# A change to a kernel

A Trainium2 kernel in raw Bass. Each change is traced through the code before it is run; then its result is given, and at the end why.

## The inputs

From the reference program:

~~~python
D_MODEL = 1024
BATCH = 1
SEQ = 512
DEPTH = 1
MEM_LEN = 256
A_HEADS = 8
A_HEAD_DIM = 64
A_WIDTH = A_HEADS * A_HEAD_DIM
MOBA_BLOCK = 256
MOBA_TOPK = 3
Q_BLOCK = 128
G_HEADS = 4
G_WIDTH = D_MODEL - A_WIDTH
G_HEAD_V = G_WIDTH // G_HEADS
G_KEY_WIDTH = G_WIDTH // 2
G_HEAD_K = G_KEY_WIDTH // G_HEADS
G_GATE_RANK = 16
G_GATE_NORM = 16.0
G_CHUNK = 64
MIX_WIDTH = A_WIDTH + G_WIDTH
IN_SPLITS = (A_WIDTH, A_WIDTH, A_WIDTH, G_KEY_WIDTH, G_KEY_WIDTH, G_WIDTH, G_GATE_RANK, G_WIDTH)
IN_COLS = 3 * A_WIDTH + 2 * G_KEY_WIDTH + G_WIDTH + G_GATE_RANK + G_WIDTH
X_HEADS = 4
X_HEAD_DIM = D_MODEL // X_HEADS
D_FF = 4 * D_MODEL
RP_BUCKETS = 32
RP_MAX_DIST = 128
EPS = 1e-6
GMLP_WIDTH = 512
GMLP_GROUPS = 4
GMLP_GROUP_DIM = GMLP_WIDTH // GMLP_GROUPS
CHUNK = 128
ATTN_PATTERNS = ((128, 1), (512, 4), (2048, 16))
N_ATTN_GROUPS = len(ATTN_PATTERNS)
HEADS_PER_GROUP = 4
HEAD_DIM = 128
ATTN_GROUP_WIDTH = HEADS_PER_GROUP * HEAD_DIM
ROPE_DIM = HEAD_DIM // 4
def setup_inputs(seed=0):
    out = dict(first_inputs(seed))
    for name, value in second_inputs(seed + 1).items():
        if name != "x":
            out[name + "_2"] = value
    return out
def setup_inputs(seed=0):
    import zlib
    import numpy as np
    out = dict(_drawn_inputs(seed))
    spreads = {}
    factors = {'norm_xattn': 8.0,
     'norm_mem': 6.001,
     'b_gate_2': 8.0,
     'ln_v_bias_2': 5.854,
     'norm_mlp': 3.855}
    for name, (base, spread) in spreads.items():
        noise = np.random.default_rng([zlib.crc32(name.encode()), seed]).standard_normal(out[name].shape)
        drawn = base * np.exp(spread * noise) if base else spread * noise
        out[name] = __import__('jax').numpy.asarray(drawn.astype(out[name].dtype))
    for name, factor in factors.items():
        out[name] = (out[name] * factor).astype(out[name].dtype)
    return out
~~~

## The kernel

This version passes the check below. Parts that the changes do not touch are left out, as marked.

~~~python
import math
from contextlib import ExitStack
from itertools import chain
import numpy as np
import concourse.bass as bass
from concourse import mybir
F32 = mybir.dt.float32
F32R = mybir.dt.float32r
I32 = mybir.dt.int32
ACT = mybir.ActivationFunctionType
ALU = mybir.AluOpType
AX = mybir.AxisListType
P = 128
T = 512
TT = T // P
D = 1024
KC = D // P
M = 256
MT = M // P
A_HEADS, A_DIM = 8, 64
G_HEADS, G_DK, G_DV, G_RANK = 4, 64, 128, 16
G_NORM = 16.0
X_HEADS, X_DIM = 4, 256
FF = 4096
# ... lines 25 to 27 left out
RADIUS = 64
# ... lines 29 to 33 left out
LEVELS = (64, 32, 16, 8, 4, 2, 1)
# ... lines 35 to 44 left out
NCOLS = _at
# ... lines 46 to 50 left out
def stream_groups():
# ... lines 52 to 60 left out
    for p in range(PATTERNS):
        out += [("w_in_2", 0, D, 1024 + (PATTERNS * n + p) * width, 512) for n in range(3)]
    out += [("w_in_2", 0, D, 512 * n, 512) for n in (1, 0)]
    out += [("w_in_2", 0, D, 1024 + 3 * PATTERNS * width + 512 * n, 512) for n in range(4)]
    out += [("w_branch_a_2", 0, 512, 0, D), ("w_branch_b_2", 0, 512, 0, D)]
    out += [("w_out_2", 0, D, 512 * n, 512) for n in range(2)]
    out += mlp("w_up_2", "w_down_2")
    return out
GROUPS = stream_groups()
# ... lines 70 to 76 stand in the diff
    def __init__(self, n, slot, source, load):
        self.n, self.slot, self.source, self.load = n, slot, source, load
class Step:
# ... lines 80 to 86 stand in the diff
        self.rows, self.half, self.bank, self.blk, self.mid = rows, half, bank, blk, mid
        self.first, self.splits = first, splits
        self.ready, self.qk_ready, self.after = ready, qk_ready, after
        self.tiles, self.gains, self.chunks, self.row, self.row_n = tiles, gains, chunks, row, row_n
        self.of = of
        self.fused = fused
        self.units, self.tiles_free, self.held = units, tiles_free, held
        self.roped, self.packed, self.rstd, self.xn, self.hi, self.xrows, self.smax, self.merged = (
            roped, packed, rstd, xn, hi, xrows, smax, merged)
# ... lines 96 to 101 stand in the diff
class Schedule:
    def __init__(self):
        self.items, self.body, self.open = [], None, []
        self.fills, self.counts = [0] * 8, {}
# ... lines 106 to 121 left out
    def count(self, name, n):
        c = [self.counts.get(name, 0), 0]
        self.counts[name] = c[0] + n
        if self.body is not None:
            self.open.append((c, ("count", name)))
        return c
    def add(self, kind, banks=(), counts=(), **more):
        fields = dict(more)
        for name, n in dict(counts).items():
            fields[name] = self.count(name, n)
        st = Step(kind, list(banks), [self.fill(b) for b in banks], **fields)
        (self.items if self.body is None else self.body).append(st)
        return st
# ... lines 135 to 147 left out
    def units_of(self, g):
        out, first = [], self.n_units
# ... lines 150 to 177 left out
        elif kind in UNITS:
# ... lines 179 to 182 left out
        self.before = (list(self.fills), dict(self.counts), self.group, self.n_units, self.n_raw, self.n_down)
        self.again = [u.slot for u in self.coming]
    def end_loop(self):
        fills, counts, group, n_units, n_raw, n_down = self.before
# ... lines 187 to 212 left out
    def gemm(self, *args, **more):
        for _ in self.bank_steps(*args, **more):
            pass
    def bank_steps(self, out, major, src, rows=KC, banks=4, halves=1, ready=None, blk=0, mid=None, dst=None, p=None,
             after=None, fused=False, pairs=False, by_tile=False, halved=None, of=None, in_parts=False, banks_at=None):
# ... lines 218 to 224 left out
        steps = halves * banks
        free = [] if g == 0 else [(b, self.fills_of(b)) for b in ((3, 5) if pairs else (self.last_bank,))]
        for i in range(steps):
# ... lines 228 to 231 left out
            splits_lo = None
            if by_tile:
                self.early_free = free
                splits = [self.split_of(u, free) for u in (self.coming[0:2] if i == 0 else [])]
                splits_lo = splits[0:1]
            elif out == "mix" and blk == 1:
                self.early_free = free
                splits = [self.split_of(u, free) for u in (self.coming[0:2] if i == 0 else [])]
            elif in_parts:
                self.early_free, splits = free, []
            elif halved:
                splits = [self.split_of(u, free) for u in (self.coming if i == 0 else [])]
            elif out == "kx":
                self.early_free, splits = free, []
            elif out == "va":
                self.early_free = free
                splits = [self.split_of(u, free) for u in (self.coming[i:i + 1] if i < 2 else [])]
            elif pairs:
                at_step = {0: self.coming[0:4], 2: self.coming[4:6], 3: self.coming[6:7]}.get(i, [])
                when = [("tile", self.count("tile_done", 0), (2 if i == 3 else 0) + j) for j in range(2)]
                splits = [self.split_of(u, free if i == 0 else [when[j]]) for j, u in enumerate(at_step)]
            else:
                at_step = [u for j, u in enumerate(self.coming) if (0 if fused else j * steps // 4) == i]
                splits = [self.split_of(u, free) for u in at_step]
            counts = {"up": {"sq": 1}, "mix": {"yg": 1}, "merge": {"hi": 1, "merged": 1}, "rope": {"packed": 1}, "vx": {"hi": 1}}.get(out, {})
            together_at = (i % 2 == 1) if pairs else i == steps - 1
            halves_ready = halved if i == steps - 1 else None
            st = self.add("gemm", [bank], counts, out=out, major=major, src=src, rows=rows, half=half,
                          first=(b == 0), splits=splits, splits_lo=splits_lo, units=[self.placed(u) for u in self.mine],
                          ready=ready if i == (1 if pairs else steps - 1 if fused else 0) else None, bank=bank, nth=b, halved=halves_ready, blk=blk, mid=mid, dst=dst, p=p,
                          after=after, part=self.count("lo_a", 0))
# ... lines 263 to 269 left out
            elif fused or pairs:
# ... lines 271 to 275 left out
                if pairs and i == 3:
                    st.tiles_free = (0, 1, 2)
                    self.count("tile_done", 3)
            if i == steps - 1:
                self.last_bank = bank
            yield st
    def ahead(self, steps):
        out, self.items = self.items, []
        for _ in steps:
# ... lines 285 to 291 stand in the diff
        self.coming = self.units_of(g + 1)
        if self.body is not None and self.group == self.before[2] + 4:
            for u, slot in zip(self.coming, self.again):
                u.slot = slot
# ... lines 296 to 303 stand in the diff
            splits = []
            for u in self.coming:
                after = place.get(u.slot, -1)
# ... lines 307 to 313 stand in the diff
    value, growth = count
    if turn is None or growth == 0:
# ... lines 316 to 321 stand in the diff
OWN = [(i, i) for i in range(TT)]
SCORES = (3, 4, 5, 6, 7)
# ... lines 324 to 327 left out
def make_schedule():
# ... lines 329 to 331 left out
    def go(steps, n):
        for _ in range(n):
            next(steps, None)
    def scale_rms(src, tt, at_):
        if at_ == "evac":
            at_ = ready()
        return s.add("scale_rms", src=src, n=tt, ready=at_)
    def scale_by(src, tt):
        st = s.add("scale", counts={"rstd": 1, "xn": 1}, src=src, n=tt)
# ... lines 341 to 345 left out
    def transposed(tiles, gains, dst, src, of=None):
        chunks = [4, 5, 6, 7, 0, 1, 2, 3] if src == "mix" else list(range(KC))
        st = s.add("turn", range(KC), {"hi": KC}, tiles=tiles, gains=gains, dst=dst, src=src, chunks=chunks,
                   ready=all_out() if src == "mix" else None, of=of)
        return [(chunks.index(c), st.fill[chunks.index(c)], 1) for c in range(KC)]
    def norm(gain, dst, tiles=TT, of=None):
        return transposed(tiles, [gain] * KC, dst, s.scaled, of)
    def square(mode, tt, half, st, row_n):
        made = s.count(("xg_first", "xg_last")[half], 1)
        s.gained[mode, tt] = made[0]
        sq = s.add("square", counts={"sq_sum": 1}, mode=mode, n=tt, half=half, row_n=row_n, made=made, ready=[(st.bank, st.fill[0], 1)])
# ... lines 357 to 361 left out
    def moments(mode, tt, yg=None):
        st = s.add("moments", (), {"rstd": 1}, mode=mode, n=tt, yg=yg, mean=s.added["mix" if mode == "mix" else (mode, tt)])
        s.rstd_at[mode, tt] = st.rstd[0]
    def apply(mode, tt):
        counts = {"final": {"xn": 1}, "mix": {"xrows": 2}, "last": {}}[mode]
        from_psum = mode == "mix"
        st = s.add("apply", (), counts, mode=mode, n=tt, rstd=[s.rstd_at[mode, tt], 0],
                   made=None if from_psum else [s.gained[mode, tt], 0], ready=s.gained[mode, tt] if from_psum else None)
        s.applied[tt] = st.xrows
        s.scaled_at[tt] = st.xn
    def again(tt):
        made = [s.counts.get("sq_sum", 0), 0]
        guard(("again", tt), ("sq_sum", made), (tt, tt + 1), EPS)
        st = s.add("again", (), {"rstd": 1, "sq_sum": 2}, n=tt, xrows=s.applied[tt], mean=s.added["again", tt])
        s.rstd_at["again", tt] = st.rstd[0]
    def gain(tt):
        st = s.add("gain", (), {"xn": 2}, n=tt, rstd=[s.rstd_at["again", tt], 0])
# ... lines 379 to 381 left out
        st = s.add("turn2", (b, b + 1), mode=mode, n=tt, xn=s.scaled_at[tt])
        s.turned[tt] = st
        return filled_by(st)
    def turned(tt, sides=(0, 1), lowered_too=True):
# ... lines 386 to 389 left out
    def lowered(tt, sides=(0, 1)):
        for g in sides:
            s.add("lowered", n=tt, half=g, of=s.turned[tt], made=s.turned[tt, g].hi)
    def tile_by_tile(steps, work):
        for tt in range(TT):
            go(steps, 1)
            work(tt)
    def ready():
        return [(b, s.fills_of(b), 0) for b in range(4)]
    def all_out():
        return [(b, s.fills_of(b), 0) for b in range(8)]
# ... lines 401 to 408 stand in the diff
        sums = s.count("sum_a", 4)
        s.add("parts", held=s.count("lo_a", 7), sum_a=sums, sq=s.count("sq", 0), dst=dst)
        up()
        down(first=True)
        up()
        down()
        s.begin_loop((CHUNKS - 4) // 2)
        for _ in range(2):
# ... lines 417 to 430 stand in the diff
    s.add("start", n=0, splits=[s.split_of(u, []) for u in s.coming[0:1]])
    act_ready = norm("norm_mix", "act", of="opening")
    s.add("start", n=1, splits=[s.split_of(u, []) for u in s.coming[1:4]])
    s.gemm("glaqk", "T", "act", ready=act_ready, fused=True)
# ... lines 435 to 437 left out
    steps = s.bank_steps("vg", "tok", "act")
# ... lines 439 to 441 left out
    last = len(LEVELS)
    s.levels = {last: s.add("level", SIDE, n=last, qk_ready=qk_ready)}
    go(steps, 4)
    steps = chain(s.bank_steps("rg", "tok", "act"), s.bank_steps("qa", "T", "act"), s.bank_steps("ka", "T", "act"),
                  s.bank_steps("va", "tok", "act", banks_at=(0, 1, 2, 0)))
# ... lines 447 to 458 left out
    for tt in range(MT):
# ... lines 460 to 473 left out
        st = s.add("mem_turn", banks, {"hi": len(chunks)}, chunks=chunks, xn=s.scaled)
# ... lines 475 to 485 left out
    steps = chain(s.bank_steps("kx", "T", "memT", ready=mem_ready, blk=0, banks_at=(0, 1, 0, 1)),
                  s.bank_steps("kx", "T", "memT", blk=1, banks_at=(0, 1, 0, 1)),
                  s.bank_steps("vx", "tok", "memT", banks=2, blk=0), s.bank_steps("vx", "tok", "memT", banks=2, blk=1))
    for p in range(1, A_HEADS // 2):
# ... lines 490 to 502 left out
        else:
            go(steps, 1)
            first = s.items.pop()
# ... lines 506 to 517 left out
    st = s.add("og_turn", (4, 5, 6, 7), {"hi": 4})
# ... lines 519 to 525 left out
    steps = s.bank_steps("qx", "T", "act", ready=act_ready, blk=0)
# ... lines 527 to 530 left out
    steps = s.bank_steps("qx", "T", "act", blk=1)
# ... lines 532 to 541 left out
    xo = s.ahead(s.bank_steps("add", "tok", "mid", dst="x", blk=0, in_parts=True))
# ... lines 543 to 557 left out
    tile_by_tile(s.bank_steps("add", "tok", "mid", dst="x", blk=1), lambda tt: scale("x", tt, "evac"))
# ... lines 559 to 561 left out
    roped = [None]
    def project(p, halved=None, of=None):
        for dst in ("q", "k"):
            yield from s.bank_steps("rope", "T", "act", halved=halved if dst == "q" else None, of=of, dst=dst, p=p, after=roped[0])
            roped[0] = s.add("rope", counts={"roped": 1, "packed": 0}, dst=dst, p=p).roped
    def first_end(steps):
        turned_at = [None] * TT
        for tt in range(TT):
# ... lines 570 to 585 left out
        of = []
        s.add("half", of=of, ready=turned_at[0] + turned_at[1], banks_of=(0, 3))
        lowered(2)
        apply("final", 3)
        turned_at[3] = turn2("final", 3)
        turned(3)
        s.add("half", of=of, ready=[], banks_of=(3, 4))
        s.add("row2", counts={"rstd": 1, "xrows": TT}, made=[s.gained["final", 0], 0])
# ... lines 594 to 600 stand in the diff
        v_ready, mine = ready(), roped[0]
        qk_banks = lambda h: (4, 5) if p == 0 else (4 + h % 2,)
        t_banks = (4, 5) if p == 0 else (6,)
        steps = project(p + 1) if p + 1 < PATTERNS else s.bank_steps("v", "tok", "act")
        qk = s.add("bt_qk", qk_banks(0), {"smax": 1}, h=0, p=p, roped=mine)
        for h in range(B_HEADS):
            go(steps, 1)
            t = s.add("bt_t", t_banks, h=h, p=p, ready=filled_by(qk))
# ... lines 609 to 628 left out
    steps = s.bank_steps("gate", "T", "act", blk=0)
    go(steps, 4)
    s.add("ybsum", ready=attended)
    steps = s.bank_steps("gate", "T", "act", blk=1)
# ... lines 633 to 645 left out
    first = list(s.bank_steps("mix", "tok", "act", ready=merged_ready, blk=0))
    guard("mix", ("sq_mix", first[-1].yg), (4, 8), EPS)
    steps, turned_at = s.bank_steps("mix", "tok", "act", blk=1), []
    for tt in range(TT):
        st = next(steps)
# ... lines 651 to 666 left out
    of = []
# ... lines 668 to 671 left out
    s.add("park", ready=all_out()[4:])
    s.gemm("up", "T", "act", pairs=True, halved=turned_at[2] + turned_at[3], of=of)
    def second_end(steps):
        for tt in range(TT):
            square("last", tt, 0, next(steps), 5)
            if tt >= 1:
                apply("last", tt - 1)
            square("last", tt, 1, next(steps), 5)
# ... lines 680 to 686 stand in the diff
    with ExitStack() as ctx:
        def sem(name):
            return ctx.enter_context(nc.semaphore(name))
        slab_bytes = 212800 + 8 * 1024
        base = -(-nc.sbuf_base // 64) * 64
        ctx.enter_context(nc.sbuf_tensor("slab", [P, slab_bytes], mybir.dt.uint8, align_bytes=64))
        top = [0]
        KB = 1024
        region = {}
# ... lines 696 to 707 left out
        act_hi = place("act_hi", "act", [KC, T], F32R)
        act_lo = place("act_lo", "act", [KC, T], F32R, 16 * KB)
# ... lines 710 to 713 left out
        def const(name, shape, dtype=F32, rows=P):
            n = int(np.prod(shape)) * 4
            t = nc.alloc_sbuf_tensor_at(name, [rows] + shape, dtype, offset=base + region["const"] + cat[0])
# ... lines 717 to 720 left out
        cols = const("cols", [NCOLS])
# ... lines 722 to 725 left out
        rstd = const("rstd", [16])
        phase = cat[0]
# ... lines 728 to 734 left out
        nmax = const("nmax", [A_HEADS, TT])
# ... lines 736 to 791 left out
        sq = place("sq", "v", [4, T])
        s1, s2, s3, s4 = (place(name, "u", [2, 2 * P], skip=2 * n * KB) for n, name in enumerate(("s1", "s2", "s3", "s4")))
        a_hi = place("a_hi", "mid", [7, 2, 2 * P], F32R)
        a_lo = place("a_lo", "mid", [7, 2, 2 * P], F32R, 14 * KB)
        t2 = place("t2", "mid", [WORDS], skip=28 * KB)
# ... lines 797 to 802 stand in the diff
        sums = {dst: place(f"sums_{dst}", where, [4, 2, 512]) for dst, where in (("x", "y"), ("y", "x"))}
        sums_of = {dst: {f"q{n}": sums[dst][:, k] for k, n in enumerate((1, 6, 5, 7))} for dst in "xy"}
# ... lines 805 to 826 left out
        psum = ctx.enter_context(nc.psum_tensor("banks", [P, 8, 512], F32))
# ... lines 828 to 830 left out
        x_dram = nc.dram_tensor("x_dram", [P, TT * D], F32).ap()
# ... lines 832 to 842 left out
        fold_made, parked, x_again = sem("fold_made"), sem("parked"), sem("x_again")
        sq_made = sem("sq_made")
        hi_a, lo_a, sum_a = sem("hi_a"), sem("lo_a"), sem("sum_a")
# ... lines 846 to 858 left out
        smax, shares_made, row_scored = sem("smax"), sem("shares_made"), sem("row_scored")
# ... lines 860 to 863 left out
        packed, roped = sem("packed"), sem("roped")
# ... lines 865 to 871 left out
        merged = sem("merged")
        stored = sem("stored")
# ... lines 874 to 877 left out
        sq_mix, sq_sum, mean_made = sem("sq_mix"), sem("sq_sum"), sem("mean_made")
# ... lines 879 to 896 left out
        def wait_ready(eng, ready, turn):
            for b, count, plus in ready:
                wait(eng, bank_free[b], at(count, turn, plus))
# ... lines 900 to 918 left out
        def block_sums(eng, st, turn):
            eng.wait_ge(sq_made, at(st.sq, turn))
            wait(eng, lo_a, at(st.held, turn))
            eng.tensor_tensor(s1[:], sq[:, 0:2, low_], sq[:, 2:4, low_], ALU.add).then_inc(sum_a, 1)
            eng.wait_ge(sum_a, at(st.sum_a, turn, 1))
            eng.tensor_tensor(s3[:], sq[:, 0:2, top_], sq[:, 0:2, low_], ALU.subtract).then_inc(sum_a, 1)
            eng.tensor_tensor(s2[:], s1[:], sq[:, 0:2, top_], ALU.subtract).then_inc(sum_a, 1)
            eng.wait_ge(sum_a, at(st.sum_a, turn, 3))
            eng.tensor_tensor(s4[:], sq[:, 2:4, top_], s2[:], ALU.subtract).then_inc(sum_a, 1)
# ... lines 928 to 933 stand in the diff
            if st.out == "kx":
                return kx[:, 4 * st.blk + b, :], psum[:, st.bank, 0:M], 1.0, b in (1, 2)
# ... lines 936 to 954 left out
        def _(sp):
# ... lines 956 to 971 left out
            while n < len(s.loads):
# ... lines 973 to 984 left out
                if s.loads[n][0] == "raw" and turns > 2:
                    with sp.Fori(0, turns) as turn:
# ... lines 987 to 991 left out
                    n += 1
            for tt in range(TT):
# ... lines 994 to 1000 stand in the diff
            def product(out_ap, lhs, rhs, start, stop):
                pe.matmul(out_ap, lhs[0], rhs[0], start=start, stop=False)
# ... lines 1003 to 1008 left out
            def begin(bank, count, turn):
                wait(pe, bank_free[bank], at(count, turn))
            def gemm(st, turn):
                if st.fused is None:
                    return
                if st.halved is not None:
                    half_of(st.fused, 1, st.halved, turn)
                    return
                if not st.fused:
                    begin(st.bank, st.fill[0], turn)
                if st.after == "yb" and st.half == 0 and st.bank == 0:
                    pe.wait_ge(yb_split, 1)
                for k in range(st.rows):
                    tile = k // 2 + st.half * (st.rows // 2)
                    if (st.first or st.fused) and k % 2 == 0:
                        pe.wait_ge(lo_w, at(st.units[tile][0], turn, 1))
                    if st.rows == 4 and st.out == "add" and st.first and st.half == 0 and k == 0:
                        pe.wait_ge(lo_a, at(st.part, turn))
                    if st.ready is not None:
                        wait_ready(pe, st.ready[k:k + 1], turn)
                    for one in st.fused or (st,):
                        if st.fused and k == 0:
                            begin(one.bank, one.fill[0], turn)
                        mm = contract(one, k, tile)
                        if k == st.rows - 1:
                            mm.then_inc(bank_done[one.bank], 1)
                    if k % 2 == 1 and tile in st.tiles_free:
                        mm.then_inc(tile_done, 1)
# ... lines 1037 to 1359 left out
        def _(act):
            step = [0]
            def then(ins):
                step[0] += 1
                ins.then_inc(act_step, 1)
                act.wait_ge(act_step, step[0])
# ... lines 1366 to 1386 left out
            def gemm(st, turn):
# ... lines 1388 to 1437 left out
                elif st.out == "merge":
                    act.wait_ge(merged, at(st.merged, turn, 1))
                    act.activation(act_hi[:, 4 * st.half + b, :], gate[st.half][:, b, :], ACT.Copy).then_inc(hi_made, 1)
            def handle(st, turn):
                k = st.kind
                if k == "start":
                    split(st, turn)
                    if st.n == 1:
                        act.wait_ge(glr_in, 16)
                        act.wait_ge(pad_made, 2)
                        act.activation(g_both[:, :, 0:G_RANK], g_raw[:], ACT.Copy).then_inc(glr_hi, 1)
                        act.activation(g_both[:, :, 2 * G_RANK:3 * G_RANK], g_raw[:], ACT.Copy).then_inc(glr_hi, 1)
                elif k == "gemm":
# ... lines 1451 to 1456 stand in the diff
                            b, count = st.of[j]
                            act.wait_ge(bank_done[b], at(count, turn))
                            part_hi(st, j, turn)
# ... lines 1460 to 1470 stand in the diff
                    act.wait_ge(sq_made, at(st.sq, turn))
                    for j in range(7):
# ... lines 1473 to 1488 left out
                elif k == "square":
                    tt, part = st.n, slice(512 * st.half, 512 * st.half + 512)
                    halves = [sumsq[:, 4 + tt:5 + tt], sumsq[:, 8 + tt:9 + tt]]
# ... lines 1492 to 1501 left out
                elif k == "moments":
# ... lines 1503 to 1507 left out
                    first = one(sumsq, 4)
                    if st.mode == "final":
                        first = one(sumsq, 12)
# ... lines 1511 to 1516 left out
                elif k == "again":
                    tt = st.n
                    halves = [sumsq[:, tt:tt + 1], sumsq[:, 12 + tt:13 + tt]]
# ... lines 1520 to 1555 left out
                elif k == "farprep":
                    act.wait_ge(cum_made, 2)
                    then(act.activation(q_far[:], cum[:], ACT.Exp, scale=1.0 / G_NORM))
                    last = cum[:].rearrange("q c (t n) -> q c t n", t=TT)[:, :, :, P - 1]
# ... lines 1560 to 1653 left out
                elif k == "ybsplit":
                    act.wait_ge(yb_sum, 1)
                    wait_ready(act, st.ready, turn)
                    act.activation(mid_hi[1][:], u_b[0][:], ACT.Copy).then_inc(hi_made, 1)
# ... lines 1658 to 1661 left out
        def _(dve):
            step = [0]
            def then(ins):
                step[0] += 1
                ins.then_inc(dve_step, 1)
                dve.wait_ge(dve_step, step[0])
            def split(st, turn):
                for n, slot, kind, raw, load, free in st.splits_lo:
                    split_waits(dve, free, turn)
# ... lines 1671 to 1698 stand in the diff
                if plain is not None and not plain[3]:
                    filled()
                    dve.tensor_scalar(plain[0], plain[1], plain[2], None, ALU.mult).then_inc(bank_free[b], 1)
                elif st.out == "vx":
                    part = slice(512 * st.blk, 512 * st.blk + 512)
                    dve.wait_ge(hi_made, at(st.hi, turn, 1))
                    dve.tensor_tensor(vx_lo[:, b, part], psum[:, b, :], vx_hi[:, b, part], ALU.subtract).then_inc(bank_free[b], 1)
                elif st.out == "rg":
                    dve.wait_ge(sig_made, b + 1)
                    dve.tensor_tensor(sg[:, b, :], psum[:, b, :], sg[:, b, :], ALU.mult).then_inc(bank_free[b], 1)
                elif st.out == "add":
                    filled()
                    dst = {"x": x, "y": y}[st.dst]
# ... lines 1712 to 1717 stand in the diff
                    dve.wait_ge(bank_free[b], at(st.fill[0], turn, 1))
                    dve.tensor_tensor(sq[:, b, :], sq[:, b, :], sq[:, b, :], ALU.mult).then_inc(sq_made, 1)
                    if st.nth == TT - 1:
                        split(st, turn)
                elif st.out == "rope":
                    dve.wait_ge(packed, at(st.packed, turn, 1))
                    dve.tensor_copy(per_pattern(qk_b[st.dst][st.p][:, b, :], st.p), natural(psum[:, b, :], st.p)).then_inc(bank_free[b], 1)
                elif st.out == "mix":
                    dve.wait_ge(row_in, 16 * 4)
                    dve.wait_ge(sq_mix, at(st.yg, turn, 1))
                    cols_of = slice(512 * st.blk, 512 * st.blk + 512)
                    dve.tensor_tensor(h_tok[:, st.nth, cols_of], psum[:, b, :], row[:, cols_of], ALU.mult).then_inc(bank_free[b], 1)
                elif st.out == "bra":
                    filled()
                    g = gate[st.half][:, b, :]
                    dve.tensor_tensor(g, psum[:, b, :], g, ALU.mult).then_inc(bank_free[b], 1)
                elif st.out == "merge":
# ... lines 1735 to 1737 left out
                    dve.tensor_tensor(ga, ga, gb, ALU.add).then_inc(merged, 1)
                    split(st, turn)
                    if (st.half, b) == (1, TT - 1):
                        dve.wait_ge(hi_made, at(st.hi, turn, 1))
                        dve.tensor_tensor(act_lo[:, 4 + b, :], ga, act_hi[:, 4 + b, :], ALU.subtract).then_inc(bank_free[b], 1)
            def handle(st, turn):
                k = st.kind
                if k == "start":
                    split(st, turn)
                    if st.n == 1:
                        dve.wait_ge(glr_hi, 2)
                        for n in range(2):
                            hi, lo = (slice(k * G_RANK, k * G_RANK + G_RANK) for k in (2 * n, 2 * n + 1))
                            dve.tensor_tensor(g_both[:, :, lo], g_raw[:], g_both[:, :, hi], ALU.subtract).then_inc(glr_lo, 1)
                elif k == "gemm":
# ... lines 1753 to 1758 stand in the diff
                        dve.wait_ge(bank_done[b], at(st.fill[t], turn, 1))
                        kept = INTO[st.n] in sums_of[st.dst]
                        if kept:
                            part = sums_of[st.dst][INTO[st.n]][:, t, :]
                        else:
                            rows, cols = INTO[st.n]
                            part = dst[:, 2 * rows + t, 512 * cols:512 * cols + 512]
# ... lines 1766 to 1787 left out
                elif k == "apply":
                    tt, xg = st.n, gained[st.mode]
                    r = rstd[:, tt:tt + 1]
                    dve.wait_ge(rstd_made, at(st.rstd, turn, 1))
                    if st.mode == "mix":
                        wait_ready(dve, st.ready, turn)
                    else:
                        dve.wait_ge(xg_first, at(st.made, turn, 1))
                    if st.mode == "final":
                        dve.wait_ge(row2_in, 16)
                        dve.scalar_tensor_tensor(h_tok[:, tt, :], xg[:, tt, :], r, row2[:], ALU.mult, ALU.mult).then_inc(xn_made, 1)
                    elif st.mode == "mix":
                        dve.wait_ge(x_rows, TT)
                        for half in range(2):
                            part = slice(512 * half, 512 * half + 512)
                            dve.scalar_tensor_tensor(x[:, tt, part], xg[:, tt, part], r, x[:, tt, part], ALU.mult, ALU.add
                                                     ).then_inc(x_rows, 1)
                        dve.wait_ge(x_rows, at(st.xrows, turn, 2))
                    else:
# ... lines 1807 to 1813 stand in the diff
                    dve.wait_ge({"sq_sum": sq_sum, "sq_mix": sq_mix}[signal], at(count, turn, 1))
                    mean = sumsq[:, st.chunks[0]:st.chunks[1]]
                    dve.tensor_scalar(mean, mean, st.half, None, ALU.add).then_inc(mean_made, 1)
                elif k == "gain":
                    tt = st.n
                    dve.wait_ge(rstd_made, at(st.rstd, turn, 1))
# ... lines 1820 to 1824 left out
                elif k == "lowered":
                    g = st.half
                    b = st.of.banks[g]
                    dve.wait_ge(hi_made, at(st.made, turn, 1))
# ... lines 1829 to 1861 left out
                elif k == "level":
                    dve.wait_ge(own_clear, 1)
                    dve.wait_ge(const_in, 32)
                    if st.n < len(LEVELS):
                        size = LEVELS[st.n]
                        halves = lambda ap: ap.rearrange("q n (b s l) -> q n b s l", s=2, l=size)[:, :, :, 1, :]
# ... lines 1868 to 2085 left out
        def _(pool):
# ... lines 2087 to 2097 left out
            def handle(st, turn):
                k = st.kind
                if k == "tsum":
                    if st.ready is not None:
                        wait_ready(pool, st.ready, turn)
                    first = [4 * c for c in st.held]
# ... lines 2104 to 2106 left out
                    pool.tensor_tensor(t1[:], w_down[:, 1, :], w_down[:, 0, :], ALU.subtract).then_inc(sum_w, 1)
                    pool.wait_ge(down_in[3], at(landed_at, turn, 16))
                    pool.wait_ge(sum_w, at(first, turn, 1))
                    pool.tensor_tensor(t2[:], w_down[:, 3, :], t1[:], ALU.subtract).then_inc(sum_w, 1)
                    pool.tensor_tensor(w_down[:, 1, :], w_down[:, 3, :], w_down[:, 1, :], ALU.subtract).then_inc(sum_w, 1)
                    pool.wait_ge(down_in[2], at(landed_at, turn, 16))
                    pool.wait_ge(sum_w, at(first, turn, 2))
# ... lines 2114 to 2131 stand in the diff
                        pool.wait_ge(hi_made, at(st.hi, turn, 1))
                        pool.tensor_tensor(act_lo[:, 4 * st.half + b, :], gate[st.half][:, b, :], act_hi[:, 4 * st.half + b, :],
                                           ALU.subtract).then_inc(bank_free[b], 1)
# ... lines 2135 to 2169 left out
                    pool.dma_start(ws_t[:], a["w_spatial_t"]).then_inc(ws_in, 16)
                    pool.dma_start(bs_row[:].rearrange("q g t -> q (g t)"), a["b_spatial_2"].partition_broadcast(P)).then_inc(ws_in, 16)
                elif k == "park":
# ... lines 2173 to 2186 stand in the diff
                    if st.n == TT - 1 and st.mode != "last":
                        if st.mode == "mix":
                            wait_ready(pool, st.ready, turn)
                        else:
                            pool.wait_ge(xg_first, at(st.made, turn, 1))
                            pool.wait_ge(xg_last, at(st.made, turn, 1))
                        if st.mode == "final":
# ... lines 2194 to 2196 left out
                elif k == "row2":
                    for tt in range(TT):
                        pool.wait_ge(rstd_made, at(st.rstd, turn, 1))
                        pool.wait_ge(xg_first, at(st.made, turn, tt + 1))
                        pool.wait_ge(xg_last, at(st.made, turn, tt + 1))
                        pool.tensor_scalar(x[:, tt, :], y[:, tt, :], rstd[:, 4 + tt:5 + tt], None, ALU.mult).then_inc(x_rows, 1)
# ... lines 2203 to 2208 left out
                elif k == "ybsum":
                    pool.wait_ge(wide_in[0], 16)
                    wait_ready(pool, st.ready, turn)
                    pool.tensor_tensor(u_b[0][:], u_b[0][:], wide[0][:].rearrange("q t h -> q h t"), ALU.mult).then_inc(yb_first, 1)
# ... lines 2213 to 2219 left out
                elif k == "joint":
# ... lines 2221 to 2223 left out
                    pool.dma_start(share_dram.rearrange("p (q v) -> q p v", q=P), share[:].rearrange("q p t h -> q p (t h)")).then_inc(share_out, 16)
                    pool.wait_ge(share_out, 16)
# ... lines 2226 to 2231 stand in the diff
                c_, e_, l_ = view(cum[:]), view(ex_g[:]), view(lev[n % 2][:])
                q_, k_ = view(qk_g[:, 0:2, :]), view(qk_g[:, 2:4, :])
# ... lines 2234 to 2237 left out
                pool.tensor_tensor(e_[:, :, 0, :], ref, c_[:, :, 0, :], ALU.subtract).then_inc(lev_diff, 1)
                pool.tensor_tensor(e_[:, :, 1, :], c_[:, :, 1, :], ref, ALU.subtract).then_inc(lev_diff, 1)
                if n >= 2:
                    for b, count in zip(s.levels[n - 2].banks, s.levels[n - 2].fill):
                        pool.wait_ge(bank_done[b], at(count, None, 1))
                pool.wait_ge(lev_exp, n + 1)
                pool.tensor_tensor(l_[:, :, 0, :], k_[:, :, 0, :], e_[:, :, 0, :], ALU.mult).then_inc(lev_made, 1)
                pool.tensor_tensor(l_[:, :, 1, :], q_[:, :, 1, :], e_[:, :, 1, :], ALU.mult).then_inc(lev_made, 1)
# ... lines 2246 to 2259 left out
    half = ROPE_DIM // 2
# ... lines 2261 to 2273 left out
def lay_out(inputs):
# ... lines 2275 to 2278 left out
    for name, r0, rows, c0, n in GROUPS:
# ... lines 2280 to 2288 left out
    up = inputs["w_gate_up"][0]
# ... lines 2290 to 2307 left out
~~~

## The check

Each version is built for the chip and then run in the instruction-level simulator with its race detector on. The run must end, and the outputs must be finite and agree with the reference within bounds. A version can fail by a data race, a semaphore race, a deadlock, NaN or inf, wrong values, a read of memory that it has not written, or a refusal by the build. The simulator fills memory that was never written with NaN and refuses most reads of bytes that still belong to an earlier tile.

## Change 1, to the kernel above

~~~diff
--- before.py
+++ after.py
@@ -70,7 +70,7 @@
 RAW = 2
 def seven(g):
     name, row0 = GROUPS[g][:2]
-    return name in ("w_down", "w_down_2") and row0 < FF - 2 * T
+    return name in ("w_down", "w_down_2") and row0 < FF - T
 UNITS = ("b11", "b21", "t2", "t1", "t3", "b22", "t4")
 INTO = ("q1", (0, 0), "q6", "q5", "q7", (0, 1), (1, 0))
 class Unit:
@@ -80,7 +80,7 @@
     def __init__(self, kind, banks, fill, *, n=0, h=0, p=None, out=None, major=None, src=None, dst=None, rows=KC,
                  half=0, first=False, splits=(), ready=None, bank=0, blk=0, mid=None,
                  after=None, tiles=TT, gains=(), chunks=(), row=None, row_n=0, qk_ready=None,
-                 of=None, fused=(), units=(), tiles_free=(), held=None, roped=None, packed=None, rstd=None, xn=None, hi=None, xrows=None, smax=None, merged=None, nmax=None, part=None, sum_a=None, sq=None, nth=0, halved=False, mode=None, made=None, splits_lo=None, yg=None, banks_of=(0, TT), mean=None, sq_sum=None):
+                 of=None, fused=(), units=(), tiles_free=(), held=None, roped=None, packed=None, rstd=None, xn=None, hi=None, xrows=None, smax=None, merged=None, nmax=None, part=None, sum_a=None, sq=None, nth=0, halved=False, mode=None, made=None, splits_lo=None, yg=None, banks_of=(0, TT), mean=None, sq_sum=None, last=False):
         self.kind, self.banks, self.fill = kind, banks, fill
         self.n, self.h, self.p = n, h, p
         self.out, self.major, self.src, self.dst = out, major, src, dst
@@ -96,6 +96,7 @@
         self.part, self.sum_a, self.sq = part, sum_a, sq
         self.nth, self.halved, self.mode, self.made = nth, halved, mode, made
         self.yg, self.banks_of = yg, banks_of
+        self.last = last
         self.mean, self.sq_sum = mean, sq_sum
         self.nmax = nmax
         self.splits_lo = splits if splits_lo is None else splits_lo
@@ -285,7 +286,7 @@
             pass
         out, self.items = self.items, out
         return out
-    def products(self, dst, first=False):
+    def products(self, dst, first=False, last=False):
         g = self.group
         self.group += 1
         self.mine = self.coming
@@ -296,8 +297,12 @@
         place = {u.slot: j for j, u in enumerate(self.mine)}
         ends = []
         squared = self.count("sq", 0)
-        sums = self.add("sums", counts={"sum_a": 4}, sq=squared, held=self.count("lo_a", 0)).sum_a
-        held = self.count("lo_a", 7)
+        if last:
+            sums, held = None, self.count("lo_a", 4)
+            self.add("whole", held=held, sq=squared)
+        else:
+            sums = self.add("sums", counts={"sum_a": 4}, sq=squared, held=self.count("lo_a", 0)).sum_a
+            held = self.count("lo_a", 7)
         for j in range(7):
             bank = 4 + 2 * (j % 2)
             banks = (bank, bank + 1)
@@ -307,7 +312,7 @@
                 if after + 1 == j:
                     splits.append(self.split_of(u, [ends[after]] if after >= 0 else [(3, self.fills_of(3))]))
             ends.append((bank + 1, self.cell(self.fills[bank + 1] + 1, ("bank", bank + 1))))
-            yield self.add("product", banks, n=j, dst=dst, first=first, splits=splits,
+            yield self.add("product", banks, n=j, dst=dst, first=first, last=last, splits=splits,
                            units=[self.placed(self.mine[j])], held=held, of=ends, sum_a=sums, sq=squared)
         self.last_bank = 5
 def at(count, turn, plus=0):
@@ -316,6 +321,8 @@
         return value + plus
     assert value + plus > 0
     return turn * growth + (value + plus)
+FOLDS = {"x": 0, "y": 6}
+LAST_FOLD = {"x": 6, "y": 11}
 SIDE = (4, 5, 6, 7)
 CAUSAL = [(i, k) for i in range(TT) for k in range(i + 1)]
 BAND = [(n // 2, (n + 1) // 2) for n in range(2 * TT - 1)]
@@ -401,8 +408,8 @@
     def filled_by(st):
         return [(b, f, 1) for b, f in zip(st.banks, st.fill)]
     def run_mlp(dst, after_last, last):
-        def up(after=None):
-            s.gemm("up", "T", "act", pairs=True, dst=dst, after=after)
+        def up():
+            s.gemm("up", "T", "act", pairs=True, dst=dst)
         def down(first=False):
             for _ in s.products(dst, first):
                 pass
@@ -417,14 +424,13 @@
             up()
             down()
         s.end_loop()
-        s.add("whole", held=s.count("lo_a", 1), sq=s.count("sq", 0), dst="parts")
-        up(after="fold")
-        after_last()
-        steps = s.bank_steps("add", "tok", "parts", rows=4, halves=2, dst=dst)
-        go(steps, 1)
-        s.add("whole", held=s.count("lo_a", 4), sq=s.count("sq", 0), dst="act")
-        go(steps, 16)
-        s.add("unpark", ready=ready(), dst=dst)
+        up()
+        for st in s.products(dst, last=True):
+            taken = filled_by(st)
+            if st.n == 0:
+                after_last(taken)
+                s.add("unpark", ready=taken, dst=dst)
+            s.add("fold", n=st.n, ready=taken, dst=dst)
         last(s.bank_steps("add", "tok", "act", rows=4, halves=2, dst=dst, by_tile=True))
     for tt in range(TT):
         scale("x", tt, "x")
@@ -594,7 +600,7 @@
         s.project0 = project(0, turned_at[2] + turned_at[3], of)
         go(s.project0, 4)
     s.gemm("up", "T", "act", ready=act_ready, pairs=True)
-    run_mlp("x", lambda: s.add("load2", ready=all_out()), first_end)
+    run_mlp("x", lambda taken: s.add("load2", ready=taken), first_end)
     go(s.project0, 16)
     for p in range(PATTERNS):
         s.gemm("v2", "tok", "act", p=p)
@@ -680,7 +686,7 @@
             moments("last", tt)
         next(steps, None)
         apply("last", 3)
-    run_mlp("y", lambda: None, second_end)
+    run_mlp("y", lambda taken: None, second_end)
     return s
 def two_blocks(nc, a, out):
     s = make_schedule()
@@ -797,6 +803,7 @@
         t1 = place("t1", "more", [WORDS])
         t4 = place("t4", "more", [WORDS], skip=4 * KB)
         w_down = nc.alloc_sbuf_tensor_at("w_down", [P, 4, WORDS], F32, offset=base + region["const"] + phase)
+        x_late = nc.alloc_sbuf_tensor_at("x_late", [P, TT, D], F32, offset=base + region["const"] + phase)
         top_, low_ = slice(0, 2 * P), slice(2 * P, T)
         parts = (sq[:, 0:2, top_], sq[:, 2:4, top_], s2[:], s1[:], s3[:], s4[:], sq[:, 2:4, low_])
         part_sums = (0, 0, 3, 1, 2, 4, 0)
@@ -928,6 +935,9 @@
         def part_lo(eng, st, j, turn):
             eng.wait_ge(hi_a, at(st.held, turn, j + 1))
             eng.tensor_tensor(a_lo[:, j], parts[j], a_hi[:, j], ALU.subtract).then_inc(lo_a, 1)
+        def quarters(dst):
+            rows_of = {"x": x, "y": y}[dst]
+            return [rows_of[:, 2 * rows:2 * rows + 2, 512 * cols_:512 * cols_ + 512] for rows in range(2) for cols_ in range(2)]
         def copies_of(st):
             b, half = st.nth, st.half
             full = psum[:, st.bank, :]
@@ -994,7 +1004,7 @@
                 for half in range(2):
                     cols_of = slice(512 * half, 512 * half + 512)
                     sp.wait_ge(out_made, 2 * tt + half + 1)
-                    sp.dma_start(out[P * tt:P * tt + P, cols_of], x[:, tt, cols_of]).then_inc(stored, 16)
+                    sp.dma_start(out[P * tt:P * tt + P, cols_of], x_late[:, tt, cols_of]).then_inc(stored, 16)
             sp.wait_ge(stored, 16 * 2 * TT)
         @block.tensor
         def _(pe):
@@ -1451,6 +1461,8 @@
                     gemm(st, turn)
                 elif k == "product":
                     split(st, turn)
+                    if st.last:
+                        return
                     act.wait_ge(sq_made, at(st.sq, turn))
                     for j in (st.n - 1, st.n) if st.n == 6 else (st.n - 1,):
                         if j >= 0:
@@ -1460,11 +1472,8 @@
                 elif k == "whole":
                     act.wait_ge(sq_made, at(st.sq, turn))
                     act.wait_ge(lo_a, at(st.held, turn))
-                    if st.dst == "parts":
-                        act.activation(a_hi[:, 2], sq[:, 0:2, low_], ACT.Copy).then_inc(hi_a, 1)
-                    else:
-                        for c in range(4):
-                            act.activation(act_hi[:, c, :], sq[:, c, :], ACT.Copy).then_inc(hi_a, 1)
+                    for c in range(4):
+                        act.activation(act_hi[:, c, :], sq[:, c, :], ACT.Copy).then_inc(hi_a, 1)
                 elif k == "split":
                     split(st, turn)
                 elif k == "parts":
@@ -1671,28 +1680,17 @@
                     dve.wait_ge(hi_w, at(n, turn, 1))
                     dve.tensor_tensor(w_lo[:, slot, :], landed(kind, raw), w_hi[:, slot, :], ALU.subtract).then_inc(lo_w, 1)
             def fold(st):
-                q = sums_of[st.dst]
-                dst = {"x": x, "y": y}[st.dst]
-                x11, x12, x21, x22 = (dst[:, 2 * rows:2 * rows + 2, 512 * cols:512 * cols + 512]
-                                      for rows in range(2) for cols in range(2))
-                dve.tensor_tensor(x11, x11, q["q1"], ALU.add)
-                then(dve.tensor_tensor(q["q6"], q["q6"], q["q1"], ALU.add))
-                dve.tensor_tensor(x12, x12, q["q6"], ALU.add)
-                then(dve.tensor_tensor(q["q7"], q["q7"], q["q6"], ALU.add))
-                then(dve.tensor_tensor(x21, x21, q["q7"], ALU.add))
-                if st.dst == "y":
-                    dve.tensor_tensor(x22, q["q7"], q["q5"], ALU.add)
-                else:
-                    then(dve.tensor_tensor(q["q7"], q["q7"], q["q5"], ALU.add))
-                    dve.tensor_tensor(x22, x22, q["q7"], ALU.add)
-                dve.tensor_tensor(x12, x12, q["q5"], ALU.add).then_inc(fold_made, 1)
-                dve.wait_ge(fold_made, "xy".index(st.dst) + 1)
+                at_ = FOLDS[st.dst]
+                q, (x11, x12, x21, x22) = sums_of[st.dst], quarters(st.dst)
+                if st.n == 6:
+                    dve.wait_ge(fold_made, at_ + 3)
+                    dve.tensor_tensor(x12, x12, q["q1"], ALU.add)
+                    dve.wait_ge(fold_made, at_ + 4)
+                    then(dve.tensor_tensor(x21, x21, q["q7"], ALU.add))
             def gemm(st, turn):
                 late = st.out == "merge" or st.out == "up" and st.nth == TT - 1
                 if not late:
                     split(st, turn)
-                if st.after == "fold" and st.bank == 0:
-                    fold(st)
                 b = st.bank
                 filled = lambda: wait(dve, bank_done[b], at(st.fill[0], turn, 1))
                 plain = copies_of(st)
@@ -1712,6 +1710,8 @@
                     col0 = 512 * (st.half if st.rows == 4 else st.blk)
                     if st.after == "x_back":
                         dve.wait_ge(x_back[st.nth], 16)
+                    if st.rows == 4 and st.nth >= TT // 2 and st.half == 1:
+                        dve.wait_ge(fold_made, LAST_FOLD[st.dst])
                     part = dst[:, st.nth, col0:col0 + 512]
                     dve.tensor_tensor(part, psum[:, b, :], part, ALU.add).then_inc(bank_free[b], 1)
                 elif st.out == "up":
@@ -1753,6 +1753,8 @@
                     gemm(st, turn)
                 elif k == "split":
                     split(st, turn)
+                elif k == "fold":
+                    fold(st)
                 elif k == "product":
                     dst = {"x": x, "y": y}[st.dst]
                     for t, b in enumerate(st.banks):
@@ -1807,7 +1809,7 @@
                         dve.wait_ge(x_again, 16)
                         for half in range(2):
                             part = slice(512 * half, 512 * half + 512)
-                            dve.scalar_tensor_tensor(x[:, tt, part], xg[:, tt, part], r, x[:, tt, part], ALU.mult, ALU.add
+                            dve.scalar_tensor_tensor(x_late[:, tt, part], xg[:, tt, part], r, x_late[:, tt, part], ALU.mult, ALU.add
                                                      ).then_inc(out_made, 1)
                 elif k == "guard":
                     signal, count = st.made
@@ -2114,18 +2116,16 @@
                     pool.tensor_tensor(t4[:], w_down[:, 2, :], t2[:], ALU.subtract).then_inc(sum_w, 1)
                 elif k == "sums":
                     block_sums(pool, st, turn)
-                elif k == "product":
+                elif k == "product" and not st.last:
                     for j in (st.n - 1, st.n) if st.n == 6 else (st.n - 1,):
                         if j >= 0:
                             part_lo(pool, st, j, turn)
                 elif k == "whole":
-                    pool.wait_ge(hi_a, at(st.held, turn, 1))
-                    if st.dst == "parts":
-                        pool.tensor_tensor(a_lo[:, 2], sq[:, 0:2, low_], a_hi[:, 2], ALU.subtract).then_inc(lo_a, 1)
-                    else:
-                        for c in range(4):
-                            pool.wait_ge(hi_a, at(st.held, turn, c + 1))
-                            pool.tensor_tensor(act_lo[:, c, :], sq[:, c, :], act_hi[:, c, :], ALU.subtract).then_inc(lo_a, 1)
+                    for c in range(4):
+                        pool.wait_ge(hi_a, at(st.held, turn, c + 1))
+                        pool.tensor_tensor(act_lo[:, c, :], sq[:, c, :], act_hi[:, c, :], ALU.subtract).then_inc(lo_a, 1)
+                elif k == "fold":
+                    fold_on_pool(st)
                 elif k == "gemm":
                     if st.out == "merge" and (st.half, st.bank) != (1, TT - 1):
                         b = st.bank
@@ -2173,14 +2173,11 @@
                     wait_ready(pool, st.ready, turn)
                     pool.dma_start(x_dram, x[:].rearrange("q t d -> q (t d)")).then_inc(parked, 16)
                 elif k == "unpark" and st.dst == "y":
-                    pool.wait_ge(fold_made, 2)
-                    wait_ready(pool, st.ready[0:1], turn)
-                    pool.dma_start(x[:].rearrange("q t d -> q (t d)"), x_dram).then_inc(x_again, 16)
+                    wait_ready(pool, st.ready, turn)
+                    pool.dma_start(x_late[:].rearrange("q t d -> q (t d)"), x_dram).then_inc(x_again, 16)
                 elif k == "square" and st.half == 0:
                     wait_ready(pool, st.ready, turn)
                     pool.wait_ge(row_in, 16 * st.row_n)
-                    if st.mode == "final":
-                        pool.wait_ge(fold_made, 1)
                     src = x if st.mode == "final" else y
                     pool.tensor_tensor(gained[st.mode][:, st.n, 0:512], src[:, st.n, 0:512], row[:, 0:512], ALU.mult).then_inc(xg_first, 1)
                 elif k == "apply":
@@ -2226,6 +2223,28 @@
                     wait_ready(pool, st.ready, turn)
                     for p in range(PATTERNS):
                         pool.dma_start(wide[p][:].rearrange("q t h -> q (t h)"), share_dram[p].partition_broadcast(P)).then_inc(wide_in[p], 16)
+            def fold_on_pool(st):
+                at_ = FOLDS[st.dst]
+                q, (x11, x12, x21, x22) = sums_of[st.dst], quarters(st.dst)
+                if st.n in (1, 2, 3, 4):
+                    wait_ready(pool, st.ready, None)
+                if st.n == 1:
+                    pool.tensor_tensor(x11, x11, q["q1"], ALU.add).then_inc(fold_made, 1)
+                elif st.n == 2:
+                    pool.tensor_tensor(q["q6"], q["q6"], q["q1"], ALU.add).then_inc(fold_made, 1)
+                    pool.wait_ge(fold_made, at_ + 2)
+                elif st.n == 3:
+                    pool.tensor_tensor(q["q1"], q["q6"], q["q5"], ALU.add).then_inc(fold_made, 1)
+                elif st.n == 4:
+                    pool.tensor_tensor(q["q7"], q["q7"], q["q6"], ALU.add).then_inc(fold_made, 1)
+                    pool.wait_ge(fold_made, at_ + 4)
+                    if st.dst == "y":
+                        pool.tensor_tensor(x22, q["q7"], q["q5"], ALU.add).then_inc(fold_made, 1)
+                    else:
+                        pool.tensor_tensor(q["q5"], q["q7"], q["q5"], ALU.add).then_inc(fold_made, 1)
+                        pool.wait_ge(fold_made, at_ + 5)
+                        pool.tensor_tensor(x22, x22, q["q5"], ALU.add).then_inc(fold_made, 1)
+                    pool.wait_ge(fold_made, LAST_FOLD[st.dst])
             def level(n, st):
                 size = LEVELS[n]
                 view = lambda ap: ap.rearrange("q c (b s l) -> q (c b) s l", s=2, l=size)
~~~

### Trace

1. The hunks, in order.
 - `seven`: the limit moves from `FF - 2 * T` to `FF - T`.
 - `Step`: gains `last`.
 - `products`: with `last`, emits `whole` and `count("lo_a", 4)` instead of `sums` and 7.
 - `FOLDS`, `LAST_FOLD`: new bases and last counts for `fold_made`.
 - `run_mlp`: the first plain `add` pass becomes `products(dst, last=True)` with a `fold` after each product; `load2` and `unpark` move to product 0.
 - `x_late`: a new SBUF name on the bytes of `w_down`; the output DMA and the last `apply` use it.
 - ACT: the last `product` only splits; `whole` has one form.
 - DVE: `fold` shrinks to two adds at n = 6; `add` waits on `LAST_FOLD`.
 - Pool: `fold_on_pool` does the rest; `square` loses its `fold_made` wait.

2. Chunk count. FF / T = 8 chunks. Downs 0 and 1 run before the loop, 2 to 5 inside it, and 6 is now `products(last=True)`. Chunk 7 is the plain `add` from `act`. `row0 < 3584` makes exactly chunks 0 to 6 seven-product groups, which matches.

3. `hi_a` and `lo_a`. Down 5 makes the seven parts of chunk 6, and no code consumes a "sums" result after that. In the last call `held` is the running total before 4 more. ACT raises `hi_a` four times; Pool waits `c + 1` each time and leaves the later `lo_a` increments to unseen text only where the printed line carries none.
 The `whole` subtraction does print `.then_inc(lo_a, 1)`, so the total rises by 4. The `add` step takes `part=self.count("lo_a", 0)` after that, so PE waits for all four. The numbers agree.

4. `act_hi` overwritten in `whole` while PE still reads it in up 7? ACT waits `sq_made` at `st.sq`, taken after that up's four squares. Each square follows its bank's `bank_done`, so PE has finished reading. Closed.

5. `x_late` over `w_down`. Size: 4 × 1024 × 4 B = 16 KiB per partition, against [4, WORDS], where `t4` is placed with skip 4 KiB after `t1`, consistent with WORDS = 1024. Are the last `w_down` reads over before `unpark`?
 The seven units are split during the pairs `up`: `coming[0:4]`, `[4:6]`, `[6:7]`. DVE waits `hi_w` before each low half, so ACT's reads precede it. The t-units need Pool's `sum_w` results. `unpark` waits for `bank_free` of product 0's banks 4 and 5, raised by DVE after those splits, and DVE is strict FIFO by the Trainium skill's TensorE page. No chunk-6 reader remains. Chunk 7 is not a seven group, so no `w_down` load should follow. The last `apply` waits `x_again` 16 before reading. Closed as far as printed.

6. `fold_made` counts. For x, Pool raises 1 (x11), 2 (q6), 3 (new q1), 4 (q7), 5 (q5), 6 (x22); `LAST_FOLD` is 6. For y, base 6: 7, 8, 9, 10, then 11 for x22; `LAST_FOLD` is 11. Only Pool increments it, in program order with waits at the second and fourth. No ambiguous wait appears.

7. Arithmetic. Old: x12 gains q6 + q1 + q5; x21 gains q7 + q6 + q1; x22 gains that plus q5. New: q6 becomes q6 + q1, q1 becomes q6 + q5, q7 becomes q7 + q6, q5 becomes q7 + q5. DVE adds q1 to x12 and q7 to x21. The sums are the same, and for y, x22 is still an overwrite.

8. Pool against DVE. `INTO` gives product 0 q1, 1 x11, 2 q6, 3 q5, 4 q7, 5 x12, 6 x21. Pool waits for both banks of products 1 to 4 before the matching reads. Overwriting q1 at n = 3 follows `wait_ge(fold_made, at_ + 2)`, after both readers of the old q1. Overwriting q5 follows the wait on `at_ + 4`. Closed.

9. DVE's own adds at n = 6. What orders `x12` as written by product 5 before `tensor_tensor(x12, x12, q["q1"], ALU.add)`? Product j uses banks 4,5 for even j and 6,7 for odd j.
 - Product 6 waits for `bank_done` of 4 and 5. PE refills those after `bank_free` of product 4, so DVE has proof of products 0 to 4 only.
 - Product 5 freed 6 and 7, and no printed wait of DVE observes that increment.
 - `fold_made` at `at_ + 3` and `at_ + 4` comes from Pool, whose fold waits on products 1 to 4 alone (`if st.n in (1, 2, 3, 4)`).

10. The same question for `x21`. Product 6 writes x21 in two parts, from banks 4 and 5, immediately before the fold. Then come the x12 add, a wait on Pool's 4, and `then(dve.tensor_tensor(x21, x21, q["q7"], ALU.add))`. The `then` waits only after that read is issued. No semaphore raised by product 6 is waited on.
 The Trainium skill's VectorE page says the DRAIN does not make a same-engine read-after-write safe and that a semaphore is needed. It also says one intervening op removes the staleness measured, so values may survive; an ordering by semaphore is still absent.

11. Did the removed block have this ordering? There, x11, q1 and q6 (products 0 to 2) were read first, all covered through PE's refills. The `then` on q6 sat before x12 was read, and a `then` on q7 before x21. That self-wait on `dve_step` came after products 5 and 6 in the queue, so it covered both writes. The change drops those waits and puts none in their place. The remainder of the DVE product branch is left out; a self-wait there would close this, but no printed line shows one.

12. Remaining places. Chunk 7's `add` on x12 and x21 follows the `then`. x22 waits for `LAST_FOLD`. x11 is covered because DVE waited for `at_ + 3`. `square` in "final" mode follows DVE's later `bank_free`, so the removed wait is covered. The destination of `load2` is not printed.

13. Weighing. Values, counts, space and the `x_late` alias hold on the printed lines. The x12 and x21 accumulations read DVE's own product writes with no semaphore between, on every schedule. The forecast is a data race at the n = 6 fold, tempered by the unseen end of the product branch.

Verdict before the run: it fails with a data race (chance of passing: 40 in 100).

### Result

The version failed with a data race.

~~~text
RaceCondition: Single-core race (core 0)
READ(x_tok_49) without proper synchronization with prior op WRITE(x_tok_49) which is DVE instruction #580, but this READ is only synchronized with DVE instructions through #578.
Prior Instruction I-12329 : DVE TensorTensor wait:S[bank_done7]>=46 out=[dt.float32@x_tok_49_set+1536:[[4096, 128], [1, 512]]] in=[dt.float32@banks_set+3584:[[4096, 128], [1, 512]], dt.float32@x_tok_49_set+1536:[[4096, 128], [1, 512]]] op=AluOpType.add  update:S[bank_free7]++1
Current Instruction I-12335 : DVE TensorTensor wait:S[fold_made]>=3 out=[dt.float32@x_tok_49_set+512:[[4096, 128], [1024, 2], [1, 512]]] in=[dt.float32@x_tok_49_set+512:[[4096, 128], [1024, 2], [1, 512]], dt.float32@sums_x_152_set:[[4096, 128], [1, 1024]]] op=AluOpType.add 
~~~

## Trying a fix

Step 9 found it: I-12329, raising `bank_free7`, is product 5's second x12 write, #580; I-12335 is the n = 6 x12 add, covered only through #578. Step 10 has the same slip for x21. One wait on product 6's `bank_free`, already in `st.ready`, must cover both.

~~~diff
--- before.py
+++ after.py
@@ -1684,4 +1684,5 @@
                 q, (x11, x12, x21, x22) = sums_of[st.dst], quarters(st.dst)
                 if st.n == 6:
+                    wait_ready(dve, st.ready, None)
                     dve.wait_ge(fold_made, at_ + 3)
                     dve.tensor_tensor(x12, x12, q["q1"], ALU.add)
~~~

`st.ready` names banks 4 and 5 of product 6, whose increments come from DVE's x21 writes; product 5's x12 writes precede them in the same queue, so both reads become ordered. The increments are issued before the wait, so no deadlock appears, and no count moves. The remaining risk is later: the unseen destination of `load2`, and the `y` fold with `x_late`, which the failed run may not have reached. Chance of passing: 80 in 100.

The patched version passed the check.

The run confirms that one `wait_ready` at n = 6, which is two semaphore waits, is enough for the check in both blocks, on the simulator; the patched version was not run on a chip. It cures the fault. x12 needs product 5 alone, so its add now waits for more than its own bytes ask for; x21 needs that wait anyway. That product 6 raises `bank_free` rests on left-out lines of the product branch, though the try states it as fact. The message shows the increment for product 5, which goes through the same branch, and the passing run fits it. The printed code shows no other place to mend.

## Why change 1 failed

The rule that decides the case, from the message and the Trainium skill's VectorE page, is that program order on DVE does not order a read after a write; a completed semaphore wait that covers the write does. Before the change the `then` on q6 stood in DVE's queue after the products and before x12 was read, so it protected these lines.

On a chip the harm is not settled. The page asks for a semaphore, yet says one intervening DVE op removed the staleness measured, and product 6's adds stand between (not run).

The trace in hindsight. The forecast was right, and step 9 decided it. Step 11 left open the unseen end of the product branch; the message settles that no self-wait there covers product 5. Step 10's fault, on x21, is not named by the message; the patched version orders that read too, but no run tested it alone. Steps 2 to 8 and 12, on counts, sums and the `x_late` alias, raised no fault, and the patched version passes with all of those lines kept.

To carry over. When an in-place update is split between two engines and self-waits such as `then` are dropped, list for each remaining read the last same-engine write of those bytes and the semaphore wait that covers it. Of this engine's own writes, a wait on the other engine proves only those that the other engine waited for, directly or through a third, and those before them in this engine's queue.
